# A change to a kernel

A Trainium2 kernel in Tile for eight cores. Each change is traced through the code before it is run; then its result is given, and at the end why.

## The inputs

From the reference program:

~~~python
D_MODEL = 1024
BATCH = 1
SEQ = 1024
DEPTH = 1
ATT_GROUPS = ((128, 1), (512, 4), (2048, 16))
ATT_HEADS_PER_GROUP = 4
ATT_HEADS = ATT_HEADS_PER_GROUP * len(ATT_GROUPS)
ATT_HEAD_DIM = 128
ATT_BLOCK = 128
ATT_W = ATT_HEADS * ATT_HEAD_DIM
ATT_OUT_W = ATT_HEADS_PER_GROUP * ATT_HEAD_DIM
RET_HEADS = 4
RET_QK_DIM = D_MODEL // RET_HEADS
RET_V_DIM = 2 * D_MODEL // RET_HEADS
RET_QK_W = RET_HEADS * RET_QK_DIM
RET_V_W = RET_HEADS * RET_V_DIM
RET_CHUNK = 128
D_FF = 4 * D_MODEL
IN_SPLITS = (ATT_W, ATT_W, ATT_W, RET_QK_W, RET_QK_W, RET_V_W, RET_V_W, D_MODEL, D_MODEL)
IN_W = sum(IN_SPLITS)
EPS = 1e-6
kernel_name = 'hybrid_dilated_attention_retention_block'
_drawn_inputs = setup_float32
def setup_float32(seed: int = 0) -> dict:
    key = jax.random.key(0)
    ks = jax.random.split(key, 14)
    def nrm(k, shape, scale):
        return scale * jax.random.normal(k, shape, jnp.float32)
    return {
        'x': nrm(ks[0], (BATCH, SEQ, D_MODEL), 1.0),
        'norm1_g': 1.0 + nrm(ks[1], (DEPTH, D_MODEL), 0.02),
        'w_in': nrm(ks[2], (DEPTH, D_MODEL, IN_W), D_MODEL ** -0.5),
        'q_norm_g': 1.0 + nrm(ks[3], (DEPTH, ATT_HEADS, ATT_HEAD_DIM), 0.02),
        'k_norm_g': 1.0 + nrm(ks[4], (DEPTH, ATT_HEADS, ATT_HEAD_DIM), 0.02),
        'ret_gn_g': 1.0 + nrm(ks[5], (DEPTH, RET_V_W), 0.02),
        'ret_gn_b': nrm(ks[6], (DEPTH, RET_V_W), 0.02),
        'w_proj_a': nrm(ks[7], (DEPTH, ATT_OUT_W, D_MODEL), ATT_OUT_W ** -0.5),
        'w_proj_b': nrm(ks[8], (DEPTH, RET_V_W, D_MODEL), RET_V_W ** -0.5),
        'w_out': nrm(ks[9], (DEPTH, D_MODEL, D_MODEL), D_MODEL ** -0.5),
        'norm2_g': 1.0 + nrm(ks[10], (DEPTH, D_MODEL), 0.02),
        'w_up': nrm(ks[11], (DEPTH, D_MODEL, D_FF), D_MODEL ** -0.5),
        'w_down': nrm(ks[12], (DEPTH, D_FF, D_MODEL), D_FF ** -0.5),
    }
def setup_float32(seed=0):
    import zlib
    import numpy as np
    out = dict(_drawn_inputs(seed))
    spreads = {}
    factors = {'norm1_g': 3.518,
     'q_norm_g': 8.0,
     'k_norm_g': 8.0,
     'ret_gn_g': 8.0,
     'ret_gn_b': 8.0,
     'norm2_g': 11.417}
    for name, (base, spread) in spreads.items():
        noise = np.random.default_rng([zlib.crc32(name.encode()), seed]).standard_normal(out[name].shape)
        drawn = base * np.exp(spread * noise) if base else spread * noise
        out[name] = jnp.asarray(drawn.astype(out[name].dtype))
    for name, factor in factors.items():
        out[name] = (out[name] * factor).astype(out[name].dtype)
    return out
def setup_inputs():
    return {k: jnp.asarray(v).astype(jnp.bfloat16) for k, v in setup_float32(0).items()}
~~~

## The kernel

This version passes the check below. Parts that the changes do not touch are left out, as marked.

~~~python
import numpy as np
import ml_dtypes
import concourse.bass as bass
from concourse import mybir
BF = mybir.dt.bfloat16
F32 = mybir.dt.float32
ALU = mybir.AluOpType
ACT = mybir.ActivationFunctionType
EPS = 1e-6
P = 128
NEG = -1.0e30
MANUAL = {mybir.EngineType.PE}
LNEXP = "natural_log_exp_and_others"
GROUPS = [list(range(8))]
def input_shard_spec():
    return {"x": (None, ("core_a", "core_b", "hbm"), None)}
def _att_bias():
    i = np.arange(128)[:, None].astype(np.float64)
    j = np.arange(128)[None, :].astype(np.float64)
    out = np.zeros((4, 128, 3, 256), np.float32)
    for p in range(4):
        for g, dil in enumerate((1, 4, 16)):
# ... lines 23 to 33 left out
def _ret_table():
    b = np.arange(128)[:, None].astype(np.float64)
    c = np.arange(1024)[None, :].astype(np.float64)
    out = np.zeros((4, 128, 1024), np.float64)
    for p in range(4):
        lg = np.log(1.0 - 2.0 ** (-5.0 - p))
        d = c - b
        out[p] = np.where(d >= 0, np.exp(lg * np.maximum(d, 0.0)), 0.0) / 16.0
    return out.astype(ml_dtypes.bfloat16)
def _consts():
    eye = np.eye(128, dtype=np.float32)
    E = np.zeros((128, 4, 224), np.float32)
    for r in range(4):
        for i in range(r, 128, 4):
            E[i, r, 96 + (i - r) // 4] = 1.0
    H = np.zeros((128, 516), np.float32)
    for l in range(128):
        H[l, 4 * l + 3] = 1.0
    return np.concatenate([eye, E.reshape(128, 896), H], axis=1).astype(ml_dtypes.bfloat16)
def kernel(tc, ins, outs):
# ... lines 54 to 60 left out
    wup_d = ins["w_up"][0].rearrange("(k p) c -> p k c", p=P)
    wdn_d = ins["w_down"][0].rearrange("(k p) c -> p k c", p=P)
    c_bias = nc.inline_tensor(_att_bias(), name="c_bias")
    c_ret = nc.inline_tensor(_ret_table(), name="c_ret")
    c_mat = nc.inline_tensor(_consts(), name="c_mat")
    pid = nc.partition_id()
    odd = pid % 2
    spid = nc.sync.partition_id()
    pair = nc.sync.snap(spid // 2, min_val=0, max_val=3)
    s_odd = nc.sync.snap(spid % 2, min_val=0, max_val=1)
    s_even = nc.sync.snap(1 - s_odd, min_val=0, max_val=1)
    o_pair = nc.sync.snap(pair & (s_odd * 3), min_val=0, max_val=3)
    e_pair = nc.sync.snap(pair & (s_even * 3), min_val=0, max_val=3)
    gpid = nc.gpsimd.partition_id()
    ppair = nc.gpsimd.snap(gpid // 2, min_val=0, max_val=3)
    vec, act, pe, pool, sp = nc.vector, nc.scalar, nc.tensor, nc.gpsimd, nc.sync
    def bank(ps, tag, dtype=F32, name=None):
        n = 512 if dtype == F32 else 1024
        return ps.tile([P, n], dtype, tag=tag, name=name or tag)
    with tc.sbuf_pool(name="base", bufs=1, side="left") as base, \
            tc.sbuf_pool(name="wlate", bufs=1, side="left") as wl:
        ident = base.tile([P, 128], BF, name="ident")
        ones = base.tile([P, 128], BF, name="ones")
        sr = base.tile([P, 16, 512], BF, name="sr")
        send = sr[:, 0:8, :]
        recv = sr[:, 8:16, :]
        gat = sr[:].rearrange("p (r a) f -> p r (a f)", a=2)
        x_own = base.tile([P, 1024], BF, name="x_own")
        xT_own = base.tile([P, 8, 128], BF, name="xT_own")
        xg_own = base.tile([P, 8, 128], BF, name="xg_own")
        prow = base.tile([16, 128], BF, name="prow")
        pcol = base.tile([P, 16], F32, name="pcol")
        g2T = base.tile([P, 8, 128], BF, name="g2T")
        epst = base.tile([P, 1], F32, name="epst")
        sp.dma_start(out=x_own[:], in_=x)
        act.dma_start(out=ident[:], in_=c_mat[:, 0:128])
        for i, nm in enumerate(("norm1_g", "norm2_g")):
            act.dma_start(out=prow[8 * i:8 * i + 8, :], in_=ins[nm][0].rearrange("(k p) -> k p", p=P))
        vec.memset(ones[:], 1.0)
        vec.memset(epst[:], EPS)
        act.preload_act_table_set(LNEXP)
        wout = wl.tile([P, 8, 1024], BF, name="wout")
        XT = wl.tile([P, 16, 512], BF, name="XT")
        W3 = wl.tile([P, 24, 512], BF, name="W3")
        wup0 = wl.tile([P, 8, 512], BF, name="wup0")
        wup = [wup0[:], W3[:, 0:8, :], W3[:, 8:16, :], W3[:, 16:24, :], XT[:, 0:8, :], XT[:, 8:16, :]]
        xg_all = XT[:].rearrange("p (r a) b -> p r (a b)", a=2)
        xT = XT[:].rearrange("p (r a) (k t) -> p r (a k) t", a=2, k=4)
        wsl = W3[:].rearrange("p a b -> p (a b)").rearrange("p (s k c) -> p s k c", s=12, k=8)
        ret_cols = [(4608 + 128 * i, 256) for i in range(2)] + [(5632 + 128 * i, 256) for i in range(2)] \
            + [(6656 + 128 * i, 512) for i in range(4)] + [(8704 + 128 * i, 512) for i in range(4)]
        att_cols = [(1536 * (n % 2) + 512 * (n // 2), 128) for n in range(6)] + [(3072 + 512 * g, 128) for g in range(3)] \
            + [(10752 + 128 * i, 256) for i in range(2)] + [(8704 + 384, 512)]
        qrow = base.tile([6, 128], BF, name="qrow")
        def load_qk_norm():
            for m, nm in ((1, "k_norm_g"),):
                sp.dma_start(out=qrow[3 * m:3 * m + 3, :],
                             in_=ins[nm][0].rearrange("(g h) d -> g h d", h=4)[:, bass.ds(pair, 1), :].rearrange("g h d -> (g h) d"))
        def load_slice(i):
            (ra, rs_), (aa, as_) = ret_cols[i], att_cols[i]
            col = (s_even * ra + e_pair * rs_ + s_odd * aa + o_pair * as_).with_bounds(max_val=12672)
            return sp.dma_start(out=wsl[:, i, :, :], in_=w_in[:, :, bass.ds(col, 128)])
        for i in range(3):
            load_slice(i)
        load_qk_norm()
        def load_up(i):
            sp.dma_start(out=wup[i], in_=wup_d[:, :, i * 512:(i + 1) * 512])
        right = tc.sbuf_pool(name="wproj", bufs=1, side="right")
        wp = right.__enter__()
        wpa = wp.tile([P, 4, 1024], BF, name="wpa")
        wpb = wp.tile([P, 16, 1024], BF, name="wpb")
        wgb = wp.tile([P, 8, 1024], BF, name="wgb")
        def prefetch():
            sp.dma_start(out=wgb[:], in_=w_in[:, :, 11776:12800])
            sp.dma_start(out=wpa[:], in_=wproja)
            sp.dma_start(out=wpb[:, 0:8, :], in_=wprojb[:, 0:8, :])
            sp.dma_start(out=wpb[:, 8:16, :], in_=wprojb[:, 8:16, :])
            sp.dma_start(out=wout[:], in_=wout_d)
            load_up(0)
        def after(later, earlier):
            tc.add_manual_dep(later.ins, earlier.ins.name,
                              mybir.DependencyInfo(mybir.DependencyClass.Sync, mybir.DependencyReason.DATA), reason="queue order")
        so = base.tile([P, 2], F32, name="so")
        ro = base.tile([P, 1], F32, name="ro")
        with tc.sbuf_pool(name="pre", bufs=1, side="left") as pre_, tc.psum_pool(name="preps", bufs=1) as pps, \
                tc.manual_schedule(engines=MANUAL):
            xn_own = pre_.tile([P, 1024], BF, name="xn_own")
            gBT = pre_.tile([P, 8, 128], BF, name="gBT")
            tg = bank(pps, "tg", BF)
            pe.transpose(tg[:, 0:16], prow[0:16, :], ident[0:16, 0:16])
            vec.tensor_copy(out=pcol[:], in_=tg[:, 0:16])
            vec.tensor_copy(out=gBT[:], in_=pcol[:, 0:8].unsqueeze(2).to_broadcast([P, 8, 128]))
            pool.tensor_copy(out=g2T[:], in_=pcol[:, 8:16].unsqueeze(2).to_broadcast([P, 8, 128]))
            j1 = pre_.tile([P, 512], BF, name="j1")
            j2 = pre_.tile([P, 512], BF, name="j2")
            act.activation(out=j1[:], in_=x_own[:, 0:512], func=ACT.Square, accum_out=so[:, 0:1])
            vec.tensor_tensor_reduce(out=j2[:], in0=x_own[:, 512:1024], in1=x_own[:, 512:1024], scale=1.0 / 1024, scalar=EPS,
                                     op0=ALU.mult, op1=ALU.add, accum_out=so[:, 1:2])
            act.activation(out=ro[:], in_=so[:, 0:1], func=ACT.Ln, scale=1.0 / 1024, bias=so[:, 1:2])
            act.activation(out=ro[:], in_=ro[:], func=ACT.Exp, scale=-0.5)
            tr = bank(pps, "tr", BF)
            for k in range(8):
                pe.transpose(tr[:, k * 128:(k + 1) * 128], x_own[:, k * 128:(k + 1) * 128], ident[:])
            for hk in range(2):
                vec.tensor_scalar(out=xn_own[:, 512 * hk:512 * hk + 512], in0=x_own[:, 512 * hk:512 * hk + 512],
                                  scalar1=ro[:], scalar2=None, op0=ALU.mult)
            for hk in range(2):
                tp = bank(pps, f"tp{hk}", BF)
                for k in range(4):
                    kk = 4 * hk + k
                    pe.transpose(tp[:, k * 128:(k + 1) * 128], xn_own[:, kk * 128:(kk + 1) * 128], ident[:])
                vec.tensor_tensor(out=xg_own[:, 4 * hk:4 * hk + 4, :], in0=tp[:, 0:512].rearrange("p (k t) -> p k t", k=4),
                                  in1=gBT[:, 4 * hk:4 * hk + 4, :], op=ALU.mult)
            act.copy(out=xT_own[:].rearrange("p k t -> p (k t)"), in_=tr[:])
        xg_flat = xg_own[:].rearrange("p k t -> p (k t)")
        with tc.manual_schedule(engines={mybir.EngineType.Pool}), \
                tc.collective(replica_groups=GROUPS, shared_outs=[xg_all], sems=2) as cc:
            incs = [cc.remote_dma_broadcast_einops(xg_all[:, :, 512 * i:512 * i + 512], xg_flat[:, 512 * i:512 * i + 512],
                                                   remote_sem=cc.sems[i], repeat="R p f -> S p R f") for i in range(2)]
            first = pool.dma_start(out=qrow[0:3, :], in_=ins["q_norm_g"][0].rearrange("(g h) d -> g h d", h=4)[:, bass.ds(ppair, 1), :].rearrange("g h d -> (g h) d"))
            for i in range(2):
                cc.wait_inc(cc.sems[i], incs[i], acquire=[xg_all[:, :, 512 * i:512 * i + 512]])
        for i in range(3, 12):
            after(load_slice(i), first)
        lnexp_after, pre_silu = [], []
        def nosync(later, earlier):
            tc.add_manual_dep(later.ins, earlier.ins.name,
                              mybir.DependencyInfo(mybir.DependencyClass.NoSync, mybir.DependencyReason.DATA), reason="table order")
        def rsqrt(dst, src, bias=0.0):
            a = act.activation(out=dst, in_=src, func=ACT.Ln, bias=bias)
            e = act.activation(out=dst, in_=dst, func=ACT.Exp, scale=-0.5)
            pre_silu.append(e)
            for p_ in lnexp_after:
                nosync(a, p_)
        def drive(units, *steps):
            for u in units:
                u()
                for g in steps:
                    next(g, None)
        def drain(g):
            for _ in g:
                pass
        def first_units(units):
            for lo, hi in ((0, 4), (4, 8)):
                for pt, lhs, rhs in units:
                    for k in range(lo, hi):
                        pe.matmul(pt, lhsT=lhs(k), rhs=rhs(k), start=(k == 0), stop=(k == 7))
        def retention():
            with tc.sbuf_pool(name="ret", bufs=1, side="left") as ar, \
                    tc.sbuf_pool(name="rwork", bufs=2, side="left") as wk_, \
                    tc.psum_pool(name="rps", bufs=1) as ps:
                rt = ar.tile([P, 1024], BF, name="rt")
                gnG = ar.tile([P, 512], BF, name="gnG")
                gnB = ar.tile([P, 512], BF, name="gnB")
# ... lines 215 to 218 left out
                qT = ar.tile([P, 2, 1024], BF, name="qT")
                kT = ar.tile([P, 2, 1024], BF, name="kT")
                v = ar.tile([P, 8, 512], BF, name="v")
                sgt = ar.tile([P, 8, 512], BF, name="sgt")
                G2 = ar.tile([P, 8, 512], BF, name="G2")
                sT = [ar.tile([P, (8 - j) * 128], BF, name=f"sT{j}") for j in range(8)]
                class PS:
                    def tile(self, shape, dtype, tag=None, name=None):
                        return ps.tile(shape, dtype, tag=tag, name=name, bufs={"tp": 2, "mm": 3, "o": 3}[tag])
                psx = PS()
                sched = tc.manual_schedule(engines=MANUAL)
                sched.__enter__()
                def run_T(group, split=False):
                    units = []
                    for dst, w, d, h in group:
                        pt = bank(psx, "mm")
                        units.append((pt[:], (lambda k, w=w, d=d: wsl[:, w + d, k, :]), (lambda k, h=h: xT[:, 4 * h:4 * h + 4, k, :])))
                    if split:
                        first_units(units)
                    else:
                        for pt, lhs, rhs in units:
                            for k in range(8):
                                pe.matmul(pt, lhsT=lhs(k), rhs=rhs(k), start=(k == 0), stop=(k == 7))
                    for (pt, _, _), (dst, w, d, h) in zip(units, group):
                        if h == 0:
                            act.copy(out=dst[:, d, h * 512:(h + 1) * 512], in_=pt)
                        else:
                            vec.tensor_copy(out=dst[:, d, h * 512:(h + 1) * 512], in_=pt)
                def proj_v(t):
                    pt = bank(psx, "mm")
                    for k in range(8):
                        pe.matmul(pt[:], lhsT=xT[:, t, k, :], rhs=wsl[:, 4:8, k, :],
                                  start=(k == 0), stop=(k == 7))
                    act.copy(out=v[:, t, :], in_=pt[:])
                silus = []
                for t in range(8):
                    pool.tensor_copy(out=G2[:, t, 384:512], in_=gnB[:, 384:512])
                    pool.tensor_copy(out=sgt[:, t, 384:512], in_=gnG[:, 384:512])
                def proj_g(t):
                    pt = bank(psx, "mm")
                    for k in range(8):
                        pe.matmul(pt[:, 0:384], lhsT=xT[:, t, k, :], rhs=wsl[:, 8:11, k, :],
                                  start=(k == 0), stop=(k == 7))
                    sl = act.activation(out=sgt[:, t, 0:384], in_=pt[:, 0:384], func=ACT.Silu)
                    silus.append(sl)
                    pool.tensor_tensor(out=G2[:, t, 0:384], in0=sgt[:, t, 0:384], in1=gnB[:, 0:384], op=ALU.mult)
                    pool.tensor_tensor(out=sgt[:, t, 0:384], in0=sgt[:, t, 0:384], in1=gnG[:, 0:384], op=ALU.mult)
                def qk(j):
                    for h in range(j // 4, 2):
                        q0 = max(j, 4 * h) * 128
                        n = (h + 1) * 512 - q0
                        pt = bank(psx, "mm")
                        for d in range(2):
                            pe.matmul(pt[:, 0:n], lhsT=kT[:, d, j * 128:(j + 1) * 128], rhs=qT[:, d, q0:q0 + n],
                                      start=(d == 0), stop=(d == 1))
                        o = q0 - j * 128
                        vec.tensor_tensor(out=sT[j][:, o:o + n], in0=pt[:, 0:n], in1=rt[:, o:o + n], op=ALU.mult)
                def av(i):
                    o = bank(psx, "o")
                    for j in range(i + 1):
                        pe.matmul(o[:], lhsT=sT[j][:, (i - j) * 128:(i - j + 1) * 128], rhs=v[:, j, :],
                                  start=(j == 0), stop=(j == i))
                    st = wk_.tile([P, 6], F32, tag="st", name="st")
                    mv = wk_.tile([P, 2], F32, tag="mv", name="mv")
                    rs = wk_.tile([P, 1], F32, tag="rs", name="rs")
                    nm = wk_.tile([P, 1], F32, tag="nm", name="nm")
# ... lines 285 to 288 left out
                    nr = wk_.tile([P, 512], BF, tag="nr", name="nr")
                    act.activation(out=nr[:], in_=o[:], func=ACT.Identity, bias=nm[:], scale=rs[:])
                    t1 = wk_.tile([P, 512], BF, tag="t1", name="t1")
                    vec.tensor_tensor(out=t1[:], in0=nr[:], in1=sgt[:, i, :], op=ALU.mult)
                    t2 = wk_.tile([P, 512], BF, tag="t2", name="t2")
                    vec.tensor_tensor(out=t2[:], in0=t1[:], in1=G2[:, i, :], op=ALU.add)
                    def fin():
                        tp = bank(psx, "tp", BF)
                        for c in range(4):
                            pe.transpose(tp[:, c * 128:(c + 1) * 128], t2[:, c * 128:(c + 1) * 128], ident[:])
                        act.copy(out=send[:, i, :], in_=tp[:, 0:512])
                    return fin
                def avs(chunks):
                    f = []
                    for i in chunks:
                        f.append(av(i))
                        yield
                        if len(f) > (1 if i < 5 else 2):
                            f.pop(0)()
                    for n in f:
                        yield
                        n()
                tu = [(dst, w, d, h) for dst, w in ((qT, 0), (kT, 2)) for d in range(2) for h in range(2)]
                run_T(tu[:3], split=True)
                for u in tu[3:]:
                    run_T([u])
                load_up(1)
                for t in range(8):
                    proj_g(t)
                    qk(t)
                pre = act.preload_act_table_set(LNEXP)
                for si in silus:
                    nosync(pre, si)
                lnexp_after.append(pre)
                g = avs(range(8))
                proj_v(0)
                drive([lambda t=t: proj_v(t) for t in range(1, 8)], g)
                load_up(2)
                drain(g)
# ... lines 328 to 330 left out
        def attention():
            with tc.sbuf_pool(name="att", bufs=1, side="left") as ar, \
                    tc.sbuf_pool(name="awork", bufs=2, side="left") as wk_, \
                    tc.psum_pool(name="aps", bufs=1) as ps:
                bias = ar.tile([P, 3, 256], F32, name="bias")
                cm = ar.tile([P, 1412], BF, name="cm")
# ... lines 337 to 339 left out
                E = cm[:, 0:896].rearrange("p (r c) -> p r c", r=4)
                H = cm[:, 896:1412]
                qT = [ar.tile([P, 1024], BF, name=f"qT{g}") for g in range(3)]
                kT = [ar.tile([P, 1024], BF, name=f"kT{g}") for g in range(3)]
                va = ar.tile([P, 8, 128], BF, name="va")
                vb = ar.tile([P, 8, 256], BF, name="vb")
                xS_t = ar.tile([P, 8, 512], BF, name="xS")
                xS = [a.rearrange("p k (r l) -> p k r l", r=4) for a in (recv, xS_t[:])]
                gqk = ar.tile([P, 6], F32, name="gqk")
                class PS:
                    def tile(self, shape, dtype, tag=None, name=None):
                        return ps.tile(shape, dtype, tag=tag, name=name, bufs={"g": 3, "mm": 3, "o": 1, "den": 1}[tag])
                psx = PS()
                sched = tc.manual_schedule(engines=MANUAL)
                sched.__enter__()
                fins = []
                def proj_qk(units):
                    us = []
                    for h, g, m in units:
                        pt = bank(psx, "mm")
                        us.append((pt[:], (lambda k, g=g, m=m: wsl[:, 2 * g + m, k, :]), (lambda k, h=h: xT[:, 4 * h:4 * h + 4, k, :])))
                    first_units(us)
                    for (pt, _, _), (h, g, m) in zip(us, units):
                        sq = wk_.tile([P, 512], BF, tag="sq", name="sq", bufs=3)
                        act.activation(out=sq[:], in_=pt, func=ACT.Square)
                        def fin(pt=pt, sq=sq, h=h, g=g, m=m):
                            sp_ = bank(psx, "g")
                            pe.matmul(sp_[:], lhsT=ones[:], rhs=sq[:], start=True, stop=True)
                            rr = wk_.tile([P, 512], F32, tag="f", name="rr", bufs=3)
                            act.activation(out=rr[:], in_=sp_[:], func=ACT.Ln, scale=1.0 / 128, bias=epst[:])
                            act.activation(out=rr[:], in_=rr[:], func=ACT.Exp, scale=-0.5)
                            vec.scalar_tensor_tensor(out=(qT, kT)[m][g][:, h * 512:(h + 1) * 512], in0=pt, scalar=gqk[:, 3 * m + g:3 * m + g + 1],
                                                     in1=rr[:], op0=ALU.mult, op1=ALU.mult)
                        fins.append(fin)
                    while len(fins) > 1:
                        fins.pop(0)()
                def tok_s(ap, h, r):
                    return ap[:, h * 512:(h + 1) * 512].rearrange("p (l r) -> p l r", r=4)[:, :, r]
                def proj_va(t):
                    pt = bank(psx, "mm")
                    for k in range(8):
                        pe.matmul(pt[:, 0:128], lhsT=xT[:, t, k, :], rhs=wsl[:, 6, k, :], start=(k == 0), stop=(k == 7))
                    vec.tensor_copy(out=va[:, t, :], in_=pt[:, 0:128])
                def proj_vb(t):
                    pt = bank(psx, "mm")
                    h, r = t // 4, t % 4
                    for k in range(8):
                        pe.matmul(pt[:, 0:256], lhsT=xS[h][:, k, r, :],
                                  rhs=wsl[:, 7:9, k, :], start=(k == 0), stop=(k == 7))
                    vec.tensor_copy(out=vb[:, t, :], in_=pt[:, 0:256])
                def soft(h):
                    mA = wk_.tile([P, 4], BF, tag="mA", name="mA")
                    mB = wk_.tile([P, 4], BF, tag="mB", name="mB")
                    sA, sB = [], []
                    for u in range(4):
# ... lines 395 to 399 left out
                        s = wk_.tile([P, 256], F32, tag=f"sA{u}", name="sA", bufs=1)
# ... lines 401 to 411 left out
                        s = wk_.tile([P, 512], F32, tag=f"sB{u}", name="sB", bufs=1)
# ... lines 413 to 428 left out
                    nM = wk_.tile([P, 8], F32, tag="nM", name="nM")
                    vec.tensor_tensor(out=nM[:, 0:4], in0=pm[:, 0:4], in1=mB[:], op=ALU.max)
                    vec.tensor_tensor(out=nM[:, 4:8], in0=pm[:, 4:8], in1=mA[:], op=ALU.max)
                    nN = wk_.tile([P, 8], F32, tag="nN", name="nN")
# ... lines 433 to 437 left out
                    for u in range(4):
                        s, nA = sA[u]
                        pA = wk_.tile([P, 256], BF, tag="pA", name="pA")
                        act.activation(out=pA[:, 0:nA], in_=s[:, 0:nA], func=ACT.Exp, bias=nN[:, 4 + u:5 + u])
                        s, nB = sB[u]
                        pB = wk_.tile([P, 512], BF, tag="pB", name="pB")
# ... lines 444 to 452 left out
                        pT = wk_.tile([P, 768], BF, tag=f"pT{u}", name="pT", bufs=1)
                        vec.tensor_copy(out=pT[:, 0:n * 128], in_=tp[:, 0:n * 128])
                        pts.append((pT, nA // 128, nB // 128))
                        yield
                    def acc(dst, lhsA, lhsB):
                        for u in range(4):
                            pT, a, _ = pts[u]
# ... lines 460 to 477 left out
                    rc = wk_.tile([P, 512], F32, tag="f", name="rc", bufs=3)
                    act.activation(out=rc[:], in_=dn[:], func=ACT.Ln)
                    act.activation(out=rc[:], in_=rc[:], func=ACT.Exp, scale=-1.0)
                    yield from acc(oT, lambda kb: va[:, kb, :], lambda kt, g: vb[:, kt, g * 128:(g + 1) * 128])
                    vec.tensor_tensor(out=send[:, 4 * h:4 * h + 4, 0:128], in0=oT[:].rearrange("p (s t) -> p s t", s=4),
                                      in1=rc[:].rearrange("p (s t) -> p s t", s=4), op=ALU.mult)
                def gate(h, j):
                    pt = bank(psx, "mm")
                    for k in range(8):
                        pe.matmul(pt[:], lhsT=wsl[:, 9 + j, k, :], rhs=xT[:, 4 * h:4 * h + 4, k, :], start=(k == 0), stop=(k == 7))
                    z = wk_.tile([P, 512], F32, tag="f", name="z", bufs=3)
                    vec.tensor_scalar(out=z[:], in0=pt[:], scalar1=-80.0, scalar2=None, op0=ALU.max)
                    act.activation(out=z[:], in_=z[:], func=ACT.Exp, scale=-1.0)
                    act.activation(out=z[:], in_=z[:], func=ACT.Ln, bias=1.0)
                    dst = send[:, 4 * h:4 * h + 4, 128 + 128 * j:256 + 128 * j]
                    if j < 2:
                        act.activation(out=dst, in_=z[:].rearrange("p (s t) -> p s t", s=4), func=ACT.Exp, scale=-1.0)
                    else:
                        act.activation(out=z[:], in_=z[:], func=ACT.Exp, scale=-1.0)
                        vec.tensor_tensor(out=dst, in0=pt[:].rearrange("p (s t) -> p s t", s=4),
                                          in1=z[:].rearrange("p (s t) -> p s t", s=4), op=ALU.mult)
                def gq_prep():
                    tp = bank(psx, "g", BF)
                    pe.transpose(tp[:, 0:6], qrow[0:6, :], ident[0:6, 0:6])
                    vec.tensor_scalar(out=gqk[:, 0:3], in0=tp[:, 0:3], scalar1=128.0 ** -0.5, scalar2=None, op0=ALU.mult)
                    vec.tensor_copy(out=gqk[:, 3:6], in_=tp[:, 3:6])
                for h in range(2):
                    for k in range(8):
                        pool.tensor_copy(out=xS[h][:, k, :, :].rearrange("p r (R l) -> p R l r", R=4),
                                         in_=xT[:, 4 * h:4 * h + 4, k, :].rearrange("p R (l r) -> p R l r", r=4))
                qu = [(h, n // 2, n % 2) for n in range(6) for h in range(2)]
                gq_prep()
                proj_qk(qu[:3])
                for u in qu[3:]:
                    proj_qk([u])
                load_up(1)
                g0, g1 = soft(0), soft(1)
                proj_vb(0)
                fins.pop(0)()
                next(g0)
                drive([lambda t=t: proj_vb(t) for t in range(1, 4)], g0)
                drive([lambda t=t: (proj_va(2 * t), proj_va(2 * t + 1)) for t in range(2)], g0)
                drive([lambda t=t: proj_vb(t) for t in range(4, 8)], g0)
                drive([lambda t=t: (proj_va(2 * t), proj_va(2 * t + 1)) for t in range(2, 4)], g0, g1)
                load_up(2)
                drive([lambda h=h: gate(h, 0) for h in range(2)], g0, g1)
                gate(0, 1)
                drain(g0)
                drive([lambda h=h, j=j: gate(h, j) for h, j in ((1, 1), (0, 2), (1, 2))], g1)
                drain(g1)
                sched.__exit__(None, None, None)
        ss = base.tile([P, 8], F32, name="ss")
        for role in tc.Switch(odd, 2):
            (retention, attention)[role]()
        with tc.sbuf_pool(name="post", bufs=1, side="left") as po, tc.psum_pool(name="tps", bufs=8) as tps:
            wup += [po.tile([P, 8, 512], BF, name=f"wup{i}")[:] for i in range(6, 8)]
            wd = [po.tile([P, 32, 512], BF, name="wd0")]
            with tc.manual_schedule(engines={mybir.EngineType.Pool}), \
                    tc.collective(replica_groups=GROUPS, shared_outs=[recv], sems=1) as cc:
                (rsem,) = cc.sems
                inc = cc.remote_dma_broadcast_einops(recv, send, remote_sem=rsem, rearrange="R p S f -> S p R f")
                cc.wait_inc(rsem, inc, acquire=[recv])
                late = [pool.dma_start(out=wup[i], in_=wup_d[:, :, i * 512:(i + 1) * 512]) for i in range(3, 7)]
            w7 = sp.dma_start(out=wup[7], in_=wup_d[:, :, 7 * 512:8 * 512])
            after(w7, late[0])
            for i in range(2):
                after(sp.dma_start(out=wd[0][:, 16 * i:16 * i + 16, :], in_=wdn_d[:, 16 * i:16 * i + 16, 0:512]), late[0])
            def q4(ap):
                return ap.rearrange("p (c t) -> p c t", c=4)
            gr = po.tile([P, 4, 128], BF, name="gr")
            sgb = po.tile([P, 8, 128], BF, name="sgb")
            for hb in range(2):
                pt = bank(tps, "t")
                for c in range(4):
                    for k in range(8):
                        ct = 4 * hb + c
                        pe.matmul(pt[:, c * 128:(c + 1) * 128], lhsT=wgb[:, k, ct * 128:(ct + 1) * 128], rhs=xg_own[:, k, :],
                                  start=(k == 0), stop=(k == 7))
                act.activation(out=sgb[:, 4 * hb:4 * hb + 4, :], in_=q4(pt[:]), func=ACT.Sigmoid)
            rpair = recv.rearrange("p (h o) f -> p h o f", o=2)
            vec.tensor_tensor(out=gr[:], in0=rpair[:, :, 0, 384:512], in1=rpair[:, :, 1, 384:512], op=ALU.mult)
            yT = po.tile([P, 8, 128], BF, name="yT")
            for hb in range(2):
                pA, pB = bank(tps, "t"), bank(tps, "t")
                for c in range(4):
                    ct = 4 * hb + c
                    for k in range(4):
                        pe.matmul(pA[:, c * 128:(c + 1) * 128], lhsT=wpa[:, k, ct * 128:(ct + 1) * 128], rhs=recv[:, 2 * k + 1, 0:128],
                                  start=(k == 0), stop=(k == 3))
                t1 = po.tile([P, 4, 128], F32, tag="y1", name="y1")
                for i in range(2):
                    vec.tensor_tensor(out=t1[:, 2 * i:2 * i + 2, :], in0=q4(pA[:])[:, 2 * i:2 * i + 2, :],
                                      in1=recv[:, 2 * (2 * hb + i) + 1, 128:384].rearrange("p (a b) -> p a b", a=2), op=ALU.mult)
                for c in range(4):
                    ct = 4 * hb + c
                    for k in range(16):
                        pe.matmul(pB[:, c * 128:(c + 1) * 128], lhsT=wpb[:, k, ct * 128:(ct + 1) * 128],
                                  rhs=recv[:, 2 * (k // 4), (k % 4) * 128:(k % 4 + 1) * 128] if k % 4 < 3 else gr[:, k // 4, :],
                                  start=(k == 0), stop=(k == 15))
                t2 = po.tile([P, 4, 128], F32, tag="y2", name="y2")
                vec.tensor_tensor(out=t2[:], in0=q4(pB[:]), in1=sgb[:, 4 * hb:4 * hb + 4, :], op=ALU.mult)
                vec.tensor_tensor(out=yT[:, 4 * hb:4 * hb + 4, :], in0=t1[:], in1=t2[:], op=ALU.add)
            right.__exit__(None, None, None)
            with tc.sbuf_pool(name="late", bufs=1, side="right") as la:
                wd.append(la.tile([P, 32, 512], BF, name="wd1"))
                for i in range(2):
                    sp.dma_start(out=wd[1][:, 16 * i:16 * i + 16, :], in_=wdn_d[:, 16 * i:16 * i + 16, 512:1024])
                hT = la.tile([P, 32, 128], BF, name="hT")
                x2T = la.tile([P, 8, 128], BF, name="x2T")
                xg2 = la.tile([P, 8, 128], BF, name="xg2")
# ... lines 588 to 599 left out
                o_sb = la.tile([P, 1024], BF, name="o_sb")
                x2 = la.tile([P, 1024], BF, name="x2")
                sq = la.tile([P, 8, 128], BF, name="sq2")
                rr = la.tile([P, 1], F32, name="rr2")
                mm = la.tile([P, 1], F32, name="mm2")
                act.activation(out=sq[:], in_=x2T[:], func=ACT.Square)
                for ub in range(8):
# ... lines 607 to 612 left out
                    rl = la.tile([P, 512], F32, tag="rl", name="rl", bufs=2)
# ... lines 614 to 636 left out
~~~

## The check

Each version is built for the chip and then run in the instruction-level simulator with its race detector on. The run must end, and the outputs must be finite and agree with the reference within bounds. A version can fail by a data race, a semaphore race, a deadlock, NaN or inf, wrong values, a read of memory that it has not written, or a refusal by the build. The simulator fills memory that was never written with NaN and refuses most reads of bytes that still belong to an earlier tile. Tile gives a tile its slot at its first write; tiles of one tag take their slots in the order in which the code first writes them, while other ready work may be reordered; a deadlock over slots is found when the kernel is built.

## Change 1, to the kernel above

~~~diff
--- before.py
+++ after.py
@@ -71,8 +71,6 @@
     s_even = nc.sync.snap(1 - s_odd, min_val=0, max_val=1)
     o_pair = nc.sync.snap(pair & (s_odd * 3), min_val=0, max_val=3)
     e_pair = nc.sync.snap(pair & (s_even * 3), min_val=0, max_val=3)
-    gpid = nc.gpsimd.partition_id()
-    ppair = nc.gpsimd.snap(gpid // 2, min_val=0, max_val=3)
     vec, act, pe, pool, sp = nc.vector, nc.scalar, nc.tensor, nc.gpsimd, nc.sync
     def bank(ps, tag, dtype=F32, name=None):
         n = 512 if dtype == F32 else 1024
@@ -85,7 +83,9 @@
         send = sr[:, 0:8, :]
         recv = sr[:, 8:16, :]
         gat = sr[:].rearrange("p (r a) f -> p r (a f)", a=2)
-        x_own = base.tile([P, 1024], BF, name="x_own")
+        pre = tc.sbuf_pool(name="pre", bufs=1, side="right")
+        pre_ = pre.__enter__()
+        x_own = pre_.tile([P, 1024], BF, name="x_own")
         xT_own = base.tile([P, 8, 128], BF, name="xT_own")
         xg_own = base.tile([P, 8, 128], BF, name="xg_own")
         prow = base.tile([16, 128], BF, name="prow")
@@ -110,26 +110,21 @@
         ret_cols = [(4608 + 128 * i, 256) for i in range(2)] + [(5632 + 128 * i, 256) for i in range(2)] \
             + [(6656 + 128 * i, 512) for i in range(4)] + [(8704 + 128 * i, 512) for i in range(4)]
         att_cols = [(1536 * (n % 2) + 512 * (n // 2), 128) for n in range(6)] + [(3072 + 512 * g, 128) for g in range(3)] \
-            + [(10752 + 128 * i, 256) for i in range(2)] + [(8704 + 384, 512)]
+            + [(10752 + 128 * i, 256) for i in range(2)]
         qrow = base.tile([6, 128], BF, name="qrow")
         def load_qk_norm():
-            for m, nm in ((1, "k_norm_g"),):
+            for m, nm in ((0, "q_norm_g"), (1, "k_norm_g")):
                 sp.dma_start(out=qrow[3 * m:3 * m + 3, :],
                              in_=ins[nm][0].rearrange("(g h) d -> g h d", h=4)[:, bass.ds(pair, 1), :].rearrange("g h d -> (g h) d"))
         def load_slice(i):
-            (ra, rs_), (aa, as_) = ret_cols[i], att_cols[i]
+            (ra, rs_), (aa, as_) = ret_cols[i], att_cols[min(i, 10)]
             col = (s_even * ra + e_pair * rs_ + s_odd * aa + o_pair * as_).with_bounds(max_val=12672)
             return sp.dma_start(out=wsl[:, i, :, :], in_=w_in[:, :, bass.ds(col, 128)])
-        for i in range(3):
+        load_qk_norm()
+        for i in range(2):
             load_slice(i)
-        load_qk_norm()
         def load_up(i):
             sp.dma_start(out=wup[i], in_=wup_d[:, :, i * 512:(i + 1) * 512])
-        right = tc.sbuf_pool(name="wproj", bufs=1, side="right")
-        wp = right.__enter__()
-        wpa = wp.tile([P, 4, 1024], BF, name="wpa")
-        wpb = wp.tile([P, 16, 1024], BF, name="wpb")
-        wgb = wp.tile([P, 8, 1024], BF, name="wgb")
         def prefetch():
             sp.dma_start(out=wgb[:], in_=w_in[:, :, 11776:12800])
             sp.dma_start(out=wpa[:], in_=wproja)
@@ -140,16 +135,15 @@
         def after(later, earlier):
             tc.add_manual_dep(later.ins, earlier.ins.name,
                               mybir.DependencyInfo(mybir.DependencyClass.Sync, mybir.DependencyReason.DATA), reason="queue order")
+        mark = base.tile([P, 1], F32, name="mark")
         so = base.tile([P, 2], F32, name="so")
         ro = base.tile([P, 1], F32, name="ro")
-        with tc.sbuf_pool(name="pre", bufs=1, side="left") as pre_, tc.psum_pool(name="preps", bufs=1) as pps, \
+        with tc.psum_pool(name="preps", bufs=1) as pps, \
                 tc.manual_schedule(engines=MANUAL):
             xn_own = pre_.tile([P, 1024], BF, name="xn_own")
-            gBT = pre_.tile([P, 8, 128], BF, name="gBT")
             tg = bank(pps, "tg", BF)
             pe.transpose(tg[:, 0:16], prow[0:16, :], ident[0:16, 0:16])
             vec.tensor_copy(out=pcol[:], in_=tg[:, 0:16])
-            vec.tensor_copy(out=gBT[:], in_=pcol[:, 0:8].unsqueeze(2).to_broadcast([P, 8, 128]))
             pool.tensor_copy(out=g2T[:], in_=pcol[:, 8:16].unsqueeze(2).to_broadcast([P, 8, 128]))
             j1 = pre_.tile([P, 512], BF, name="j1")
             j2 = pre_.tile([P, 512], BF, name="j2")
@@ -170,17 +164,23 @@
                     kk = 4 * hk + k
                     pe.transpose(tp[:, k * 128:(k + 1) * 128], xn_own[:, kk * 128:(kk + 1) * 128], ident[:])
                 vec.tensor_tensor(out=xg_own[:, 4 * hk:4 * hk + 4, :], in0=tp[:, 0:512].rearrange("p (k t) -> p k t", k=4),
-                                  in1=gBT[:, 4 * hk:4 * hk + 4, :], op=ALU.mult)
+                                  in1=pcol[:, 4 * hk:4 * hk + 4].unsqueeze(2).to_broadcast([P, 4, 128]), op=ALU.mult)
             act.copy(out=xT_own[:].rearrange("p k t -> p (k t)"), in_=tr[:])
+        pre.__exit__(None, None, None)
+        right = tc.sbuf_pool(name="wproj", bufs=1, side="right")
+        wp = right.__enter__()
+        wpa = wp.tile([P, 4, 1024], BF, name="wpa")
+        wpb = wp.tile([P, 16, 1024], BF, name="wpb")
+        wgb = wp.tile([P, 8, 1024], BF, name="wgb")
         xg_flat = xg_own[:].rearrange("p k t -> p (k t)")
         with tc.manual_schedule(engines={mybir.EngineType.Pool}), \
                 tc.collective(replica_groups=GROUPS, shared_outs=[xg_all], sems=2) as cc:
             incs = [cc.remote_dma_broadcast_einops(xg_all[:, :, 512 * i:512 * i + 512], xg_flat[:, 512 * i:512 * i + 512],
                                                    remote_sem=cc.sems[i], repeat="R p f -> S p R f") for i in range(2)]
-            first = pool.dma_start(out=qrow[0:3, :], in_=ins["q_norm_g"][0].rearrange("(g h) d -> g h d", h=4)[:, bass.ds(ppair, 1), :].rearrange("g h d -> (g h) d"))
+            first = pool.memset(mark[:], 0.0)
             for i in range(2):
                 cc.wait_inc(cc.sems[i], incs[i], acquire=[xg_all[:, :, 512 * i:512 * i + 512]])
-        for i in range(3, 12):
+        for i in range(2, 12):
             after(load_slice(i), first)
         lnexp_after, pre_silu = [], []
         def nosync(later, earlier):
@@ -251,18 +251,14 @@
                                   start=(k == 0), stop=(k == 7))
                     act.copy(out=v[:, t, :], in_=pt[:])
                 silus = []
-                for t in range(8):
-                    pool.tensor_copy(out=G2[:, t, 384:512], in_=gnB[:, 384:512])
-                    pool.tensor_copy(out=sgt[:, t, 384:512], in_=gnG[:, 384:512])
                 def proj_g(t):
                     pt = bank(psx, "mm")
                     for k in range(8):
-                        pe.matmul(pt[:, 0:384], lhsT=xT[:, t, k, :], rhs=wsl[:, 8:11, k, :],
+                        pe.matmul(pt[:], lhsT=xT[:, t, k, :], rhs=wsl[:, 8:12, k, :],
                                   start=(k == 0), stop=(k == 7))
-                    sl = act.activation(out=sgt[:, t, 0:384], in_=pt[:, 0:384], func=ACT.Silu)
-                    silus.append(sl)
-                    pool.tensor_tensor(out=G2[:, t, 0:384], in0=sgt[:, t, 0:384], in1=gnB[:, 0:384], op=ALU.mult)
-                    pool.tensor_tensor(out=sgt[:, t, 0:384], in0=sgt[:, t, 0:384], in1=gnG[:, 0:384], op=ALU.mult)
+                    silus.append(act.activation(out=sgt[:, t, :], in_=pt[:], func=ACT.Silu))
+                    pool.tensor_tensor(out=G2[:, t, :], in0=sgt[:, t, :], in1=gnB[:], op=ALU.mult)
+                    pool.tensor_tensor(out=sgt[:, t, :], in0=sgt[:, t, :], in1=gnG[:], op=ALU.mult)
                 def qk(j):
                     for h in range(j // 4, 2):
                         q0 = max(j, 4 * h) * 128
@@ -309,8 +305,8 @@
                         yield
                         n()
                 tu = [(dst, w, d, h) for dst, w in ((qT, 0), (kT, 2)) for d in range(2) for h in range(2)]
-                run_T(tu[:3], split=True)
-                for u in tu[3:]:
+                run_T(tu[:2], split=True)
+                for u in tu[2:]:
                     run_T([u])
                 load_up(1)
                 for t in range(8):
@@ -352,15 +348,15 @@
                 psx = PS()
                 sched = tc.manual_schedule(engines=MANUAL)
                 sched.__enter__()
-                fins = []
+                fins, tags = [], ["mm", "mm", "mm", "o", "den"] * 3
                 def proj_qk(units):
                     us = []
                     for h, g, m in units:
-                        pt = bank(psx, "mm")
+                        pt = bank(psx, tags.pop(0))
                         us.append((pt[:], (lambda k, g=g, m=m: wsl[:, 2 * g + m, k, :]), (lambda k, h=h: xT[:, 4 * h:4 * h + 4, k, :])))
                     first_units(us)
                     for (pt, _, _), (h, g, m) in zip(us, units):
-                        sq = wk_.tile([P, 512], BF, tag="sq", name="sq", bufs=3)
+                        sq = wk_.tile([P, 512], BF, tag="sq", name="sq", bufs=4)
                         act.activation(out=sq[:], in_=pt, func=ACT.Square)
                         def fin(pt=pt, sq=sq, h=h, g=g, m=m):
                             sp_ = bank(psx, "g")
@@ -371,7 +367,7 @@
                             vec.scalar_tensor_tensor(out=(qT, kT)[m][g][:, h * 512:(h + 1) * 512], in0=pt, scalar=gqk[:, 3 * m + g:3 * m + g + 1],
                                                      in1=rr[:], op0=ALU.mult, op1=ALU.mult)
                         fins.append(fin)
-                    while len(fins) > 1:
+                    while len(fins) > 2:
                         fins.pop(0)()
                 def tok_s(ap, h, r):
                     return ap[:, h * 512:(h + 1) * 512].rearrange("p (l r) -> p l r", r=4)[:, :, r]
@@ -490,12 +486,7 @@
                     act.activation(out=z[:], in_=z[:], func=ACT.Exp, scale=-1.0)
                     act.activation(out=z[:], in_=z[:], func=ACT.Ln, bias=1.0)
                     dst = send[:, 4 * h:4 * h + 4, 128 + 128 * j:256 + 128 * j]
-                    if j < 2:
-                        act.activation(out=dst, in_=z[:].rearrange("p (s t) -> p s t", s=4), func=ACT.Exp, scale=-1.0)
-                    else:
-                        act.activation(out=z[:], in_=z[:], func=ACT.Exp, scale=-1.0)
-                        vec.tensor_tensor(out=dst, in0=pt[:].rearrange("p (s t) -> p s t", s=4),
-                                          in1=z[:].rearrange("p (s t) -> p s t", s=4), op=ALU.mult)
+                    act.activation(out=dst, in_=z[:].rearrange("p (s t) -> p s t", s=4), func=ACT.Exp, scale=-1.0)
                 def gq_prep():
                     tp = bank(psx, "g", BF)
                     pe.transpose(tp[:, 0:6], qrow[0:6, :], ident[0:6, 0:6])
@@ -506,12 +497,13 @@
                         pool.tensor_copy(out=xS[h][:, k, :, :].rearrange("p r (R l) -> p R l r", R=4),
                                          in_=xT[:, 4 * h:4 * h + 4, k, :].rearrange("p R (l r) -> p R l r", r=4))
                 qu = [(h, n // 2, n % 2) for n in range(6) for h in range(2)]
+                proj_qk(qu[:2])
                 gq_prep()
-                proj_qk(qu[:3])
-                for u in qu[3:]:
+                for u in qu[2:]:
                     proj_qk([u])
                 load_up(1)
                 g0, g1 = soft(0), soft(1)
+                fins.pop(0)()
                 proj_vb(0)
                 fins.pop(0)()
                 next(g0)
@@ -523,7 +515,7 @@
                 drive([lambda h=h: gate(h, 0) for h in range(2)], g0, g1)
                 gate(0, 1)
                 drain(g0)
-                drive([lambda h=h, j=j: gate(h, j) for h, j in ((1, 1), (0, 2), (1, 2))], g1)
+                drive([lambda h=h, j=j: gate(h, j) for h, j in ((1, 1),)], g1)
                 drain(g1)
                 sched.__exit__(None, None, None)
         ss = base.tile([P, 8], F32, name="ss")
@@ -544,7 +536,6 @@
                 after(sp.dma_start(out=wd[0][:, 16 * i:16 * i + 16, :], in_=wdn_d[:, 16 * i:16 * i + 16, 0:512]), late[0])
             def q4(ap):
                 return ap.rearrange("p (c t) -> p c t", c=4)
-            gr = po.tile([P, 4, 128], BF, name="gr")
             sgb = po.tile([P, 8, 128], BF, name="sgb")
             for hb in range(2):
                 pt = bank(tps, "t")
@@ -554,8 +545,6 @@
                         pe.matmul(pt[:, c * 128:(c + 1) * 128], lhsT=wgb[:, k, ct * 128:(ct + 1) * 128], rhs=xg_own[:, k, :],
                                   start=(k == 0), stop=(k == 7))
                 act.activation(out=sgb[:, 4 * hb:4 * hb + 4, :], in_=q4(pt[:]), func=ACT.Sigmoid)
-            rpair = recv.rearrange("p (h o) f -> p h o f", o=2)
-            vec.tensor_tensor(out=gr[:], in0=rpair[:, :, 0, 384:512], in1=rpair[:, :, 1, 384:512], op=ALU.mult)
             yT = po.tile([P, 8, 128], BF, name="yT")
             for hb in range(2):
                 pA, pB = bank(tps, "t"), bank(tps, "t")
@@ -572,7 +561,7 @@
                     ct = 4 * hb + c
                     for k in range(16):
                         pe.matmul(pB[:, c * 128:(c + 1) * 128], lhsT=wpb[:, k, ct * 128:(ct + 1) * 128],
-                                  rhs=recv[:, 2 * (k // 4), (k % 4) * 128:(k % 4 + 1) * 128] if k % 4 < 3 else gr[:, k // 4, :],
+                                  rhs=recv[:, 2 * (k // 4), (k % 4) * 128:(k % 4 + 1) * 128],
                                   start=(k == 0), stop=(k == 15))
                 t2 = po.tile([P, 4, 128], F32, tag="y2", name="y2")
                 vec.tensor_tensor(out=t2[:], in0=q4(pB[:]), in1=sgb[:, 4 * hb:4 * hb + 4, :], op=ALU.mult)
~~~

### Trace

1. The diff, hunk by hunk.
   - `gpid`, `ppair` go: Pool registers only.
   - `x_own` moves from `base` to a right-side pool `pre`.
   - `att_cols` drops to 11 entries; `att_cols[min(i, 10)]`; `load_qk_norm` writes both halves of `qrow` and comes first; two early slices; the `wproj` pool leaves this place.
   - `mark` [P,1] F32 is new; `gBT` goes.
   - `in1` of the `xg_own` multiply becomes a broadcast of `pcol`.
   - `pre` closes, then `wproj` opens on the right; `first` becomes `pool.memset(mark[:], 0.0)`; slices from 2 wait on it.
   - `proj_g` covers 512 columns; the gnB/gnG fills of columns 384:512 go.
   - `run_T` splits two units.
   - `proj_qk` takes banks from `tags`; `sq` has 4 slots; two fins stay pending.
   - `gate` loses its j=2 branch; `gq_prep` moves; one more `fins.pop(0)()`; the last gates shrink to (1,1).
   - `gr`, `rpair` go; `pB` reads `recv` for every k.

2. Names. `ppair` was read only by the old `first` DMA; that line is replaced. `gBT` had one reader, now replaced. `gr` was read only in the `pB` matmul, now changed. `prefetch` names `wgb`, `wpa`, `wpb`, but it is a function body, and those names are bound before `retention` or `attention` runs. No stale name is visible.

3. Is `x_own` read after its pool closes? Printed reads are the Square, the `tensor_tensor_reduce`, the `tr` transposes and the two `tensor_scalar` calls, all before `pre.__exit__`. The later consumer of x in transposed form can use `xT_own`, written by `act.copy` from `tr`. The left-out lines near the end were described as untouched and cannot be checked. On the right side, `pre` exits before `wproj` enters, so the pools nest. Tile releases a tile after all its accessors, so the wproj loads wait for the last read of those bytes. Closed on the printed lines.

4. The new multiply: `tp[:, 0:512]` is bf16 PSUM viewed [P,4,128]; `pcol[:, 4*hk:4*hk+4].unsqueeze(2).to_broadcast([P, 4, 128])` is fp32 SBUF with a zero step; the output is bf16 SBUF. There is one PSUM input, which the Trainium skill's PSUM page allows a VectorE instruction. hk=0 takes pcol 0..3 and hk=1 takes 4..7, matching k = 4*hk + c. `pcol` is written by the preceding VectorE copy, and Tile adds that wait. Values agree with the former `gBT`, without its bf16 copy, and the source was bf16 anyway.

5. `qrow`. m=0 writes rows 0:3 from q_norm_g, m=1 rows 3:6 from k_norm_g, with the SP value `pair`. `gq_prep` transposes rows 0:6: columns 0:3 are q, 3:6 are k. Same contents as before, with the full DMA tracked by Tile.

6. Slices. Loads i=0,1 run early, i=2..11 after `first`: twelve in all, none twice. i=11 on an odd core uses entry 10: 10752+128+256*pair, at most 11648, plus 128 gives 11776, inside 12800 and under the 12672 bound. Slot 11 is unused by attention now. On an even core i=11 is 8704+384+512*pair, exactly the fourth gate block. `proj_g` reads `wsl[:, 8:12, k, :]`, 4×128 = 512 fp32 columns, one whole bank.

7. `first`. Could slices wait for ever? The memset follows two broadcasts in Pool order and precedes both `wait_inc` calls, so it needs none of the arrivals that those calls count. `after` puts a Sync edge from the memset to each SP load. `mark` is written on all partitions and read by nobody. Pool writes SBUF, which is legal. No cycle.

8. Retention. Silu writes sgt[:, t, 0:512]; G2 = sgt·gnB; then sgt = sgt·gnG in place. Tile orders the read by G2 before the overwrite. The removed fills covered only 384:512, now written by the full-width operations. t=0, 3 and 7 write distinct rows. `av` reads full rows and `fin` writes `send[:, i, 0:512]`, so even cores send complete rows.

9. PSUM tags in `proj_qk`. Fifteen tags, twelve pops. Units 0,1,2 take mm; 3 o; 4 den; 5,6,7 mm; 8 o; 9 den; 10,11 mm. The first call leaves fins 0,1. Unit 2 pops fin 0, unit 3 fin 1, unit 4 fin 2, unit 5 fin 3. Unit 5 reuses unit 0's bank: fin 0 is past. Unit 8 reuses `o` of unit 3: fin 3 was popped at unit 5. Unit 9 reuses `den` of unit 4: fin 4 came at unit 6. Unit 11 pops fin 9, leaving 10 and 11.

10. The end of that sequence. `fins.pop(0)()` runs fin 10; `proj_vb(0)` is the ninth mm tile and takes unit 7's bank, freed at unit 9; then fin 11 runs. vb 1 and vb 2 take the banks of units 10 and 11, both finished. `o` and `den` are free before `g0` advances. At most three `sq` tiles are pending, against four slots. Banks: 3+3+1+1 = 8. `gqk` is written in `gq_prep`, before fin 0, its first reader, at unit 2. No slot cycle.

11. Space. `sq` adds 1 KiB in attention; `x_own` takes 2 KiB out of `base`, and `mark` adds one small tile. The right side holds x_own 2 + xn_own 2 + j1 1 + j2 1 = 6 KiB before wproj's 56 KiB replaces it. Attention's peak falls.

12. Values after the exchange. `pB` needs four 128-wide blocks per head: `recv[:, 2*(k//4), 384:512]` now comes whole from the even core, replacing the product with the odd core's silu. Since the silu is already inside sgt and G2, the algebra holds. Gates j=0,1 fill 128:384 on odd cores, as the `t1` multiply reads.

13. Is all of `send` written on an odd core? The printed writes are 0:128 from `soft`, 128:256 from j=0 and 256:384 from j=1. The removed j=2 wrote 384:512. `xS` uses `recv`, not `send`. Thus the broadcast of whole `send` reads 128 columns per row that no printed line writes. `sr` sits in `base`, with no earlier tile in those bytes, so they hold the NaN fill.

14. Does that NaN spread? It lands in odd rows of `recv`, columns 384:512. Post reads odd rows at 0:128 and 128:384 only; its 384:512 reads are on even rows 0,2,4,6. The former reader `rpair[:, :, 1, 384:512]` is removed. No arithmetic printed consumes it. The residual risk is a check on the DMA's source itself; the stated check lists reads of unwritten memory as a failure, while the fill mechanism shows itself through consumed values. The DMA is a plain copy, and whether a copy alone is refused remains open. `gat` covers these bytes too, but its use is in left-out lines.

15. Weighing. Slots, banks, space, names and values close. The riskiest access is the copy of unwritten send[:, :, 384:512] on odd cores; its NaN stops at `rhs=recv[:, 2 * (k // 4), ...]`, which selects even rows only. The forecast is a pass, with a refusal of that copy as the main alternative.

Verdict before the run: it passes the check (chance of passing: 68 in 100).

### Result

The version read memory that it had not written, or went out of bounds.

~~~text
concourse.bass_interp.WorkerFailure: Worker process crashed during simulation: 6 (exit code 1)
Worker 6 raised RuntimeError: Attempt to read data for sbuf tensor sr_111 (id: 8) accessed memory that's partially uninitialized
~~~

## Trying a fix

Steps 13 and 14 found it and left the copy's refusal open. "partially uninitialized" in `sr_111` fits `send[:, :, 384:512]`, unwritten on odd cores; worker 6 is not shown to be the core owning those bytes. The odd arm has to write them before the broadcast.

~~~diff
--- before.py
+++ after.py
@@ -349,4 +349,5 @@
                 sched = tc.manual_schedule(engines=MANUAL)
                 sched.__enter__()
+                pool.memset(send[:, :, 384:512], 0.0)
                 fins, tags = [], ["mm", "mm", "mm", "o", "den"] * 3
                 def proj_qk(units):
~~~

The memset covers 8 rows of 128 columns, exactly what the removed j=2 gates wrote, so `send` is complete on odd cores as it already is on even ones. Tile makes the broadcast wait for this write. The zeros reach odd rows of `recv`, columns 384:512, which no printed arithmetic reads. No tile, bank or semaphore count is added. What remains is a later fault that the stopped run hid, or a left-out reader of those columns. Chance of passing: 88 in 100.

The patched version passed the check.

The pass bears out that filling `send[:, :, 384:512]` in the odd arm is enough; the patched version was not run on a chip. The patch only quiets the check, since no printed arithmetic reads those columns in odd rows of `recv`. It costs one more Pool write on odd cores and gives up no part of the change. "The odd arm has to write them" is too strong: a memset placed before `tc.Switch` would fill them too.

## Why change 1 failed

The rule follows from the message together with the pass: a copy counts as a read, whether or not its bytes are used later. Before the change, `gate` with j=2 filled the columns on odd cores. By the printed code a chip without the memset would move stale bytes that no printed line uses, so only the checker objects.

The trace in hindsight. Step 13 holds. Step 14 went wrong where it judged the fault by whether NaN reaches arithmetic and left "whether a copy alone is refused remains open". The stated check lists "a read of memory that it has not written" as a failure in its own right, apart from NaN, and a broadcast that pushes reads its source. That list and the `send` operand were enough to forecast this failure. Step 15 ranked this certain read below a pass.

Step 14's finding that the post stage never reads those columns does hold on the printed lines, and it bears only on harm to a chip.

Steps 9 and 10 hold: unit 11 leaves fins 10 and 11, and at most three `sq` tiles are pending, those of two waiting fins and of the new unit, against four slots.

To carry over. When a change removes the writer of part of a buffer that is still sent whole, check that every column of the send source is written in each role; a copy of unwritten bytes fails this simulator even if no receiver uses them.
